# A change to a kernel

A Trainium2 kernel in raw Bass. Each change is traced through the code before it is run; then its result is given, and at the end why.

## The inputs

From the reference program:

~~~python
D_MODEL = 1024
BATCH = 1
SEQ = 1024
DEPTH = 1
CHUNK = 64
HEAD_DIM = 64
SB_HEADS = D_MODEL // 4 // HEAD_DIM
SB_WIDTH = SB_HEADS * HEAD_DIM
SB_BLOCK = 128
LRU_WIDTH = D_MODEL // 2
LRU_BLOCKS = 8
LRU_BLOCK_DIM = LRU_WIDTH // LRU_BLOCKS
LRU_C = 8.0
CONV_WIDTH = 4
SWA_HEADS = D_MODEL // 4 // HEAD_DIM
SWA_KV_HEADS = 2
SWA_GROUP = SWA_HEADS // SWA_KV_HEADS
SWA_WIDTH = SWA_HEADS * HEAD_DIM
SWA_KV_WIDTH = SWA_KV_HEADS * HEAD_DIM
WINDOW = 128
WINDOW_CHUNKS = WINDOW // CHUNK
REL_BUCKETS = 32
REL_MAX_DIST = 128
D_MIX = SB_WIDTH + LRU_WIDTH + SWA_WIDTH
D_IN = 3 * SB_WIDTH + 2 * LRU_WIDTH + SWA_WIDTH + 2 * SWA_KV_WIDTH
D_FF = 4 * D_MODEL
EPS = 1e-6
NEG_INF = -1e30
kernel_name = "hymba_style_sb_rglru_swa_encoder"
_drawn_inputs = setup_inputs
def setup_inputs(seed: int = 0) -> dict:
    key = jax.random.key(seed)
    ks = jax.random.split(key, 20)
    f32 = jnp.float32
    L = DEPTH
    def nrm(k, shape, scale):
        return jax.random.normal(k, shape, f32) * scale
    def gain(k, shape):
        return 1.0 + 0.05 * jax.random.normal(k, shape, f32)
    a0 = jax.random.uniform(ks[10], (L, LRU_WIDTH), f32, 0.9, 0.999)
    return {
        "x": jax.random.normal(ks[0], (BATCH, SEQ, D_MODEL), f32),
        "g_pre_mix": gain(ks[1], (L, D_MODEL)),
        "w_in": nrm(ks[2], (L, D_MODEL, D_IN), D_MODEL ** -0.5),
        "conv_w": nrm(ks[3], (L, CONV_WIDTH, LRU_WIDTH), CONV_WIDTH ** -0.5),
        "conv_b": nrm(ks[4], (L, LRU_WIDTH), 0.01),
        "lru_wa": nrm(ks[5], (L, LRU_BLOCKS, LRU_BLOCK_DIM, LRU_BLOCK_DIM), LRU_BLOCK_DIM ** -0.5),
        "lru_ba": nrm(ks[6], (L, LRU_WIDTH), 0.01),
        "lru_wx": nrm(ks[7], (L, LRU_BLOCKS, LRU_BLOCK_DIM, LRU_BLOCK_DIM), LRU_BLOCK_DIM ** -0.5),
        "lru_bx": nrm(ks[8], (L, LRU_WIDTH), 0.01),
        "lru_lambda": jnp.log(a0) - jnp.log1p(-a0),
        "swa_sinks": nrm(ks[9], (L, SWA_HEADS), 0.5),
        "rel_bias": nrm(ks[11], (REL_BUCKETS, SWA_HEADS), 0.5),
        "g_group": gain(ks[12], (L, D_MIX)),
        "w_out": nrm(ks[13], (L, D_MIX, D_MODEL), D_MIX ** -0.5),
        "g_post_mix": gain(ks[14], (L, D_MODEL)),
        "g_pre_mlp": gain(ks[15], (L, D_MODEL)),
        "w_ff_in": nrm(ks[16], (L, D_MODEL, D_FF), D_MODEL ** -0.5),
        "w_ff_out": nrm(ks[17], (L, D_FF, D_MODEL), D_FF ** -0.5),
        "g_post_mlp": gain(ks[18], (L, D_MODEL)),
    }
def setup_inputs(seed=0):
    import zlib
    import numpy as np
    out = dict(_drawn_inputs(seed))
    spreads = {}
    factors = {'lru_ba': 41.591, 'lru_bx': 29.392, 'swa_sinks': 200.0}
    for name, (base, spread) in spreads.items():
        noise = np.random.default_rng([zlib.crc32(name.encode()), seed]).standard_normal(out[name].shape)
        drawn = base * np.exp(spread * noise) if base else spread * noise
        out[name] = __import__('jax').numpy.asarray(drawn.astype(out[name].dtype))
    for name, factor in factors.items():
        out[name] = (out[name] * factor).astype(out[name].dtype)
    return out
~~~

## The kernel

This version passes the check below. Parts that the changes do not touch are left out, as marked.

~~~python
import math
from contextlib import ExitStack
import numpy as np
import concourse.bass as bass
from concourse import mybir
F32 = mybir.dt.float32
F32R = mybir.dt.float32r
U32 = mybir.dt.uint32
ALU = mybir.AluOpType
ACT = mybir.ActivationFunctionType
AX_X = mybir.AxisListType.X
P = 128
BANK = 512
S = 1024
D = 1024
HEAD = 64
CHUNK = 64
DFF = 4 * D
# ... lines 19 to 23 left out
CONV_WIDTH = 4
SCALE = 1.0 / math.sqrt(HEAD)
GELU_C = 2.0 * math.sqrt(2.0 / math.pi)
TOK = S // P
KD = D // P
# ... lines 29 to 32 left out
OUT_K = 4
N_OUT = 4
FILL_BANKS = 13
FF_STEP = 512
N_STEPS = DFF // FF_STEP
# ... lines 38 to 48 left out
def encoder_layer(nc, x, g_pre_mix, w_in, conv_w, conv_b, lru_wa, lru_ba, lru_wx, lru_bx,
# ... lines 50 to 53 left out
    with ExitStack() as ctx:
        K = 1024
        base = (nc.sbuf_base + 31) // 32 * 32
        ACT_AT, W_AT, STAGE_AT, Y_AT, X_AT, WORK_AT, CONST_AT = (
# ... lines 58 to 68 left out
        act_hi = at("act_hi", [P, KD, S], ACT_AT, F32R)
        act_lo = at("act_lo", [P, KD, S], ACT_AT + 32 * K, F32R)
# ... lines 71 to 81 left out
        swa_p = at("swa_p", [P, 2, TOK, P], ACT_AT + 44 * K)
        swa_pt = at("swa_pt", [P, 2, TOK, P], ACT_AT + 52 * K)
        h_back = at("h_back", [P, TOK, D], ACT_AT)
# ... lines 85 to 90 left out
        f_hi = at("f_hi", [P, OUT_K, S], X_AT, F32R)
        f_lo = at("f_lo", [P, OUT_K, S], X_AT + 16 * K, F32R)
        relu = at("relu", [P, 2, S], X_AT + 32 * K)
        work = at("work", [P, 6, S], WORK_AT)
# ... lines 95 to 99 left out
        g_pre_mix_c = const("g_pre_mix_c", KD)
        g_pre_mlp_c = const("g_pre_mlp_c", KD)
        g_group_c = const("g_group_c", KD)
# ... lines 103 to 110 left out
        sink_c = const("sink_c", 4)
# ... lines 112 to 119 left out
        m_row = const("m_row", 2 * TOK)
        sink_e = const("sink_e", 2 * TOK)
        den = const("den", 2 * TOK)
        assert cursor[0] <= nc.sbuf_top
        gate_w = work[:, 5, :].rearrange("p (m c f) -> p m c f", m=2, c=LRU_TILES)
        onehot_c = work[0:REL_BUCKETS, 0, 0:REL_SPAN + 1]
        rel_row = work[0:4, 1, 0:REL_SPAN + 1]
        flip = work[0:CHUNK, 3, 0:P]
        rel_slide = work[0:CHUNK, 2, 0:4 * P].rearrange("p (h k) -> p h k", h=4)
# ... lines 129 to 139 left out
        sumsq_ready, rs0_ready, rstd_ready = (
            sem("sumsq_ready"), sem("rs0_ready"), sem("rstd_ready"))
# ... lines 142 to 152 left out
        win_scores, win_max, win_exp, win_probs = (
            sem("win_scores"), sem("win_max"), sem("win_exp"), sem("win_probs"))
# ... lines 155 to 167 left out
        y_ready, y_added = sem("y_ready"), sem("y_added")
        xb_loaded = [sem(f"xb_loaded{i}") for i in range(2)]
        rows_loaded, y_scaled, h_ready, h_stored = (
            sem("rows_loaded"), sem("y_scaled"), sem("h_ready"), sem("h_stored"))
        hid_ready, hid_relu, hid_hi, hid_lo = (
            sem("hid_ready"), sem("hid_relu"), sem("hid_hi"), sem("hid_lo"))
        h_loaded, out_scaled, out_ready, out_stored = (
            sem("h_loaded"), sem("out_scaled"), sem("out_ready"), sem("out_stored"))
# ... lines 176 to 187 left out
        cq_t = [y[:, 6, :], y[:, 7, :]]
        ck_t, cv_t = xr[:, 8, :], xr[:, 9, :]
        o_t = [work[:, 0, :], work[:, 1, :], *[xr[:, 4 + c, :] for c in range(LRU_TILES)],
               work[:, 2, :], work[:, 3, :]]
        def w_slot(t, slot, kind):
# ... lines 193 to 198 stand in the diff
            return TOK * (n if n <= 2 else 2 * n - 2)
        def tile_copied(g, n):
            return 4 * g + 3 + n
        def slot_free(eng, g, q=None, m=None):
            if q is None:
                if 2 <= g < N_IN + 2:
                    eng.wait_ge(proj_ready, 4 * (g - 1))
                elif g >= N_IN + 2:
                    eng.wait_ge(y_ready, banks_out(g - 1 - N_IN))
            elif m == 1:
                eng.wait_ge(y_ready, Y0 + 16 * q)
            elif m < 4:
                eng.wait_ge(hid_ready, 8 * q + 4 * (m - 1))
            else:
                eng.wait_ge(y_ready, Y0 + 16 * q + 8)
        SB = [(p, half, j, max(0, P * j - BANK * half))
              for p in range(2) for half in range(HALVES)
              for j in reversed(range(4 * (half + 1)))]
# ... lines 217 to 255 left out
        def _(sp):
# ... lines 257 to 270 left out
            for half in range(2):
                for i in range(4 * half, 4 * half + 4):
                    sp.dma_start(y[:, i, :], x[0, P * i:P * (i + 1), :])\
                        .then_inc(x_loaded[half], 16)
                load_in(half, w_in[0], IN_COLS[half])
            sp.dma_start(onehot_c, onehot).then_inc(consts_loaded, 16)
            sp.dma_start(rel_c[0:REL_BUCKETS, :], rel_bias).then_inc(consts_loaded, 16)
            with nc.allow_non_contiguous_dma(reason="small vectors of one element a partition"):
                for dst, src in ((g_pre_mlp_c, g_pre_mlp), (g_group_c, g_group)):
# ... lines 280 to 288 left out
            sp.dma_start(sink_c[:, :], swa_sinks.partition_broadcast(P))\
                .then_inc(consts_loaded, 16)
            sp.wait_ge(gate_w_zero, 1)
            for m, w in enumerate((lru_wa, lru_wx)):
# ... lines 293 to 309 left out
            for i in range(4):
                sp.dma_start(x_again[:, i, :], x[0, P * i:P * (i + 1), :])\
                    .then_inc(xb_loaded[0], 16)
            sp.wait_ge(mix_lo, KD)
            sp.wait_ge(grp_sq, KD)
            for i in range(4):
                sp.dma_start(work[:, i, :], x[0, P * (i + 4):P * (i + 5), :])\
                    .then_inc(xb_loaded[1], 16)
            sp.wait_ge(grp_var, 3)
            sp.dma_start(work[:, 4, :], g_post_mix.partition_broadcast(P)).then_inc(rows_loaded, 16)
            load_in(G0, w_ff_in[0], 0)
            load_in(G0 + 1, w_ff_in[0], GRANULE)
            for i in range(TOK):
                sp.wait_ge(h_ready, i + 1)
                sp.dma_start(h_dram[P * i:P * (i + 1), :], y[:, i, :]).then_inc(h_stored, 16)
            sp.wait_ge(h_ready, TOK)
            sp.wait_ge(rows_loaded, 16)
            sp.dma_start(work[:, 4, :], g_post_mlp.partition_broadcast(P)).then_inc(rows_loaded, 16)
            load_out(G0 + 2, w_ff_out[0], (0, 2 * P), 0)
            load_out(G0 + 3, w_ff_out[0], (0, 2 * P), 512)
            with sp.Fori(1, N_STEPS) as q:
# ... lines 331 to 337 left out
            sp.wait_ge(hid_ready, 8 * N_STEPS)
            sp.dma_start(h_back[:, :, :], h_dram.rearrange("(i p) d -> p i d", p=P))\
                .then_inc(h_loaded, 16)
            for i in range(TOK):
                sp.wait_ge(out_ready, i + 1)
# ... lines 343 to 346 left out
        def _(pool):
            n = [0]
            def after(ins):
                n[0] += 1
                ins.then_inc(pool_step, 1)
                pool.wait_ge(pool_step, n[0])
            after(nc.gpsimd.memset(ident[:, :], 0.0))
            after(nc.gpsimd.affine_select(out=ident[:, :], in_=ident[:, :], compare_op=ALU.not_equal,
# ... lines 355 to 359 left out
            after(nc.gpsimd.memset(flip, 0.0))
# ... lines 361 to 365 left out
            for c in range(LRU_TILES):
                g = xr[:, 4 + c, :]
                poly = work[:, 4, :]
# ... lines 369 to 371 left out
                after(nc.gpsimd.tensor_tensor(poly, g, g, ALU.mult))
                after(nc.gpsimd.tensor_scalar(poly, poly, 0.044715, 1.0, ALU.mult, ALU.add))
                nc.gpsimd.tensor_tensor(poly, poly, g, ALU.mult).then_inc(gelu_poly, 1)
            def sum_squares(grp, tiles):
                pool.wait_ge(grp_sq, sum(len(x) for x in GROUPS[:grp + 1]))
                while len(tiles) > 1:
                    for a, b in zip(tiles[0::2], tiles[1::2]):
                        ins = nc.gpsimd.tensor_tensor(a, a, b, ALU.add)
                        if len(tiles) > 2:
                            after(ins)
                    tiles = tiles[0::2]
                ins.then_inc(sq_summed, 1)
            sum_squares(0, [xr[:, c, :] for c in range(LRU_TILES)])
            pool.wait_ge(win_out, 4)
            after(nc.gpsimd.memset(neg_ones[:, :], -1.0))
# ... lines 387 to 398 left out
            for s, (p, half, j, c0) in enumerate(SB):
# ... lines 400 to 404 left out
                if s == 1:
                    sum_squares(1, [work[:, 4, :], work[:, 5, :]])
            weights_mask(len(SB) - 1)
            sum_squares(2, [work[:, 4, :], work[:, 5, :]])
            for i in range(TOK - 2):
                pool.wait_ge(xb_loaded[i // 4], 64)
                pool.wait_ge(y_scaled, i + 1)
                nc.gpsimd.tensor_tensor(y[:, i, :], y[:, i, :],
# ... lines 413 to 419 stand in the diff
        @block.tensor
        def _(pe):
            def three_passes(dst, stat, mov, first, last):
                nc.tensor.matmul(dst, stat[0], mov[0], start=first, stop=False)
                nc.tensor.matmul(dst, stat[0], mov[1], start=False, stop=False)
                return nc.tensor.matmul(dst, stat[1], mov[0], start=False, stop=last)
            def turn_inputs(first, half, ks=range(KD)):
                for k in ks:
                    t = KD * half + k
                    if k == 0 and first == 0:
                        pe.wait_ge(x_loaded[half], 64)
                    elif k == 0:
                        pe.wait_ge(h_ready, 4 * (half + 1))
                    if t >= 4:
                        pe.wait_ge(u_lo_ready, first + t - 3)
                    elif first:
                        pe.wait_ge(y_added, Y0 - 3 + t)
                    for i in range(4):
                        mm = nc.tensor.transpose(ps[:, 4 + t % 4, P * i:P * (i + 1)],
                                                 y[:, 4 * half + i, P * k:P * (k + 1)], ident[:, :])
                    mm.then_inc(xt_ready, 1)
            def feature_major(slot, n, half, last_inc, first=None, g=None):
                whi, wlo = w_slot(w_hi, slot, "in"), w_slot(w_lo, slot, "in")
                for k in range(KD):
                    if first is not None:
                        pe.wait_ge(u_lo_ready, first + KD * half + k + 1)
                        if k % 4 == 0:
                            pe.wait_ge(w_lo_ready, 2 * g + k // 4 + 1)
                    cols = slice(P * n, P * (n + 1))
                    toks = slice(BANK * half, BANK * (half + 1))
                    mm = three_passes(ps[:, 2 * n + half, :],
                                      (whi[:, k, cols], wlo[:, k, cols]),
                                      (act_hi[:, k, toks], act_lo[:, k, toks]),
                                      k == 0, k == KD - 1)
                mm.then_inc(last_inc, 1)
            def first_granule(first, g, inc):
                turn_inputs(first, 0)
                feature_major(g % 2, 0, 0, inc, first, g)
                turn_inputs(first, 1, range(4))
# ... lines 459 to 465 stand in the diff
                    mm = nc.tensor.matmul(ps[:, 6 + i // 4, P * (i % 4):P * (i % 4 + 1)],
                                          rstd[:, i:i + 1].to_broadcast([P, P]), ident[:, :],
                                          start=True, stop=True)
                mm.then_inc(rs_spread, 1)
                feature_major(g % 2, 1, 1, inc)
            def token_major(slot, a_hi, a_lo, s, ks, bank, first=0, last=OUT_K - 1):
                whi, wlo = w_slot(w_hi, slot, "out"), w_slot(w_lo, slot, "out")
                for k in ks:
                    toks = slice(P * s, P * (s + 1))
                    mm = three_passes(ps[:, bank, :],
                                      (a_hi[:, k, toks], a_lo[:, k, toks]),
                                      (whi[:, k, :], wlo[:, k, :]), k == first, k == last)
                return mm
            pe.wait_ge(flip_ready, 1)
            def gates(c):
# ... lines 481 to 486 left out
                for m in range(2):
                    for half in range(HALVES):
                        mm = nc.tensor.matmul(ps[:, 4 + 2 * m + half, :], gate_w[:, m, c, :],
                                              work[:, 0, BANK * half:BANK * (half + 1)],
# ... lines 491 to 496 left out
            for g in range(1, N_IN):
                pe.wait_ge(w_lo_ready, 2 * (g + 1))
                for half in range(HALVES):
                    for n in range(2):
                        pe.wait_ge(proj_copied, 4 * g + 2 * half + n - 3)
                        feature_major(g % 2, n, half, proj_ready)
                if g == 1:
                    pe.wait_ge(rel_back, 16)
                    pe.wait_ge(rel_copied, 1)
                    nc.tensor.matmul(ps[:, 5, :], flip, work[0:CHUNK, 2, 0:4 * P], start=True,
# ... lines 507 to 527 left out
            def window_scores(h):
                kv, qt = h // 2, cq_t[h % 2]
                rows = slice(HEAD * kv, HEAD * (kv + 1))
# ... lines 531 to 535 left out
                if h >= 2:
                    pe.wait_ge(win_max, h - 1)
# ... lines 538 to 547 left out
            def window_turn(h):
# ... lines 549 to 553 left out
                for i in range(TOK):
                    mm = nc.tensor.transpose(ps[:, 4 + i // 4, P * (i % 4):P * (i % 4 + 1)],
                                             swa_p[:, h % 2, i, :], ident[:, :])
# ... lines 557 to 583 left out
            def scores(s):
                p, half, j, c0 = SB[s]
                if s < 2:
                    pe.wait_ge(win_max, 4)
                else:
                    pe.wait_ge(w_raw, s - 1)
                for a in range(2):
                    rows = slice(HEAD * a, HEAD * (a + 1))
                    mm = nc.tensor.matmul(ps[:, 2 * (s % 2) + a, c0:],
                                          sk_t[p][rows, P * j:P * (j + 1)],
                                          sq_t[p][rows, BANK * half + c0:BANK * (half + 1)],
# ... lines 595 to 617 left out
            def weighted(s):
                p, half, j, c0 = SB[s]
# ... lines 620 to 632 left out
            def recurrent_out(n, ks=range(OUT_K)):
                g, s = divmod(n, TOK)
                if s == 0 and ks[0] == 0:
                    pe.wait_ge(w_lo_ready, 2 * (N_IN + g + 1))
                if ks[0]:
# ... lines 638 to 641 left out
                elif n < N_EARLY:
                    pe.wait_ge(y_added, n)
                elif n < N_EARLY + 4:
                    if n == N_EARLY:
                        pe.wait_ge(y_added, N_EARLY)
# ... lines 647 to 649 left out
                else:
                    pe.wait_ge(y_added, n - 3)
                mm = token_major((N_IN + g) % 2, f_hi, f_lo, s, ks, bank_out(n))
                if ks[-1] == OUT_K - 1:
# ... lines 654 to 656 left out
            for s in range(len(SB)):
# ... lines 658 to 666 left out
                if s == 2:
                    group_sums(1, 5, work[:, 4, :])
# ... lines 669 to 673 left out
            for g in range(2, N_OUT):
                slot = (N_IN + g) % 2
                pe.wait_ge(w_lo_ready, 2 * (N_IN + g + 1))
                for s in range(TOK):
                    n = banks_out(g) + 2 * s
                    if n == 2 * TOK:
                        pe.wait_ge(o_copied, 4)
                    for i, k in enumerate((2, 0)):
                        pe.wait_ge(mix_lo, 6 + 2 * i)
                        pe.wait_ge(y_added, n + i - 3)
                        token_major(slot, act_hi, act_lo, s, (k, k + 1), bank_out(n + i),
                                    first=k, last=k + 1).then_inc(y_ready, 1)
                    if g == 2 and s == 0:
                        group_sums(2, 0, work[:, 4, :])
            def mlp_step(q, first):
                for a in range(2):
                    g = G0 + 4 * q + a
                    if first and a == 0:
                        first_granule(2 * KD, G0, hid_ready)
                        continue
                    pe.wait_ge(w_lo_ready, 2 * (g + 1))
                    for half in range(HALVES):
                        for n in range(2):
                            pe.wait_ge(hid_relu, 4 * q + 2 * a + n - 1)
                            feature_major((G0 + a) % 2, n, half, hid_ready)
                for c in range(2):
# ... lines 700 to 702 left out
                    def bank_free(s):
                        pe.wait_ge(y_added, Y0 + 16 * q + 8 * c + s - 3)
                    if c == 0:
                        for s in range(2):
# ... lines 707 to 709 left out
                            token_major(slot, f_hi, f_lo, s, range(OUT_K - 1), 4 + s % 4)
                        pe.wait_ge(hid_lo, 4 * q + 4)
                        for s in range(2):
                            token_major(slot, f_hi, f_lo, s, [OUT_K - 1], 4 + s % 4)\
                                .then_inc(y_ready, 1)
                    for s in range(2 if c == 0 else 0, TOK):
                        bank_free(s)
                        token_major(slot, f_hi, f_lo, s, range(OUT_K), 4 + s % 4)\
                            .then_inc(y_ready, 1)
            mlp_step(0, True)
            with pe.Fori(1, N_STEPS) as q:
                mlp_step(q, False)
        @block.scalar
        def _(act):
            n_step = [0]
            def after(ins):
                n_step[0] += 1
                ins.then_inc(act_step, 1)
                act.wait_ge(act_step, n_step[0])
# ... lines 729 to 733 left out
                        .then_inc(w_hi_ready, 1)
            n_squares = [0]
            def squares(i, junk):
                if n_squares[0]:
                    act.wait_ge(sumsq_ready, n_squares[0])
# ... lines 739 to 749 stand in the diff
                    .then_inc(rs0_ready, 1)
            def spread_copy():
                act.wait_ge(rs_spread, spread_copy.n)
                nc.scalar.copy(rs_row[:, :], ps[:, 6:8, :].rearrange("p b n -> p (b n)"))\
                    .then_inc(rs_row_ready, 1)
                spread_copy.n += 1
            spread_copy.n = 1
            def group_rsqrt(grp):
                cols = slice(TOK * grp, TOK * (grp + 1))
                act.wait_ge(grp_var, grp + 1)
                after(nc.scalar.activation(ln_var[:, cols], var[:, cols], ACT.Ln))
                nc.scalar.activation(rs0[:, cols], ln_var[:, cols], ACT.Exp, scale=-0.5)\
                    .then_inc(grp_rs0, 1)
            def round_inputs(first, half, gain):
                for k in range(KD):
                    t = first + KD * half + k
                    act.wait_ge(xt_ready, t + 1)
                    nc.scalar.activation(act_hi[:, k, BANK * half:BANK * (half + 1)],
                                         ps[:, 4 + t % 4, :], ACT.Copy, scale=gain[:, k:k + 1])\
# ... lines 769 to 774 left out
            round_inputs(0, 0, g_pre_mix_c)
            split_hi(0, 0)
            act.wait_ge(eps_ready, 1)
            for i in range(4):
                squares(i, work[:, 4, :])
# ... lines 780 to 786 stand in the diff
            round_inputs(0, 1, g_pre_mix_c)
            spread_copy()
            split_hi(1, 1)
            def recurrent(c):
                a, b, cc, dd, poly = (work[:, 0, :], xr[:, c, :], work[:, 1, :], work[:, 2, :],
                                      work[:, 4, :])
                act.wait_ge(gates_ready, c + 1)
                nc.scalar.activation(b, ps[:, 4:6, :], ACT.Sigmoid,
                                     bias=ba_c[:, c:c + 1]).then_inc(gate_sig, 1)
# ... lines 796 to 800 left out
                nc.scalar.activation(cc, ps[:, 6:8, :], ACT.Sigmoid,
                                     bias=bx_c[:, c:c + 1]).then_inc(gate_sig, 1)
                act.wait_ge(gelu_poly, c + 1)
                nc.scalar.activation(poly, poly, ACT.Sigmoid, scale=GELU_C).then_inc(gelu_sig, 1)
                act.wait_ge(gate_sig, 2 * c + 2)
                nc.scalar.activation(dd, b, ACT.Tanh, scale=decay_c[:, c:c + 1])\
                    .then_inc(decay_ready, 1)
                act.wait_ge(decay_ready, 2 * c + 1)
                nc.scalar.activation(b, b, ACT.Exp, scale=neg_decay_c[:, c:c + 1])\
# ... lines 810 to 829 left out
            for b in range(4):
                nc.scalar.copy(vtok[:, 2 * b:2 * b + 2, :], ps[:, 4 + b, :]).then_inc(v_copied, 1)
            act.wait_ge(v_turned, 2)
            for b in range(2):
                nc.scalar.copy(cvtok[:, 4 * b:4 * b + 4, :], ps[:, 2 + b, :]).then_inc(v_copied, 1)
# ... lines 835 to 843 stand in the diff
            group_rsqrt(0)
            for h in range(4):
                act.wait_ge(win_turned, h + 1)
                if h >= 2:
                    act.wait_ge(win_out, h - 1)
# ... lines 849 to 856 left out
                nc.scalar.activation(f_hi[:, h, :], o_t[2 + h], ACT.Copy,
                                     scale=g_group_c[:, 2 + h:3 + h]).then_inc(mix_hi, 1)
            act.wait_ge(win_copied, 2)
            for n in range(2):
                nc.scalar.activation(work[:, 4 + n, :], o_t[6 + n], ACT.Square)\
                    .then_inc(grp_sq, 1)
            def weights_exp(s):
# ... lines 864 to 867 left out
                nc.scalar.activation(sb_w[:, s % 2, :, c0:],
                                     ps[:, 2 * (s % 2):2 * (s % 2) + 2, c0:], ACT.Exp)\
                    .then_inc(w_raw, 1)
            def round_group(k, at_k):
                nc.scalar.activation(act_hi[:, at_k, :], o_t[k], ACT.Copy,
                                     scale=g_group_c[:, k:k + 1]).then_inc(mix_hi, 1)
            def output_copy(s):
                p, half = SB[s][:2]
                act.wait_ge(pv_done, s + 1)
                nc.scalar.copy(o_t[p][:, BANK * half:BANK * (half + 1)], ps[:, 4, :])\
                    .then_inc(o_copied, 1)
            for s in range(len(SB)):
# ... lines 880 to 882 left out
                after(nc.scalar.activation(e, e, ACT.Exp))
                nc.scalar.activation(e, e, ACT.Ln, bias=1.0).then_inc(sp_ln, 1)
# ... lines 885 to 904 left out
                round_group(k, k)
            for n in range(2):
                nc.scalar.activation(work[:, 4 + n, :], o_t[n], ACT.Square).then_inc(grp_sq, 1)
            if SPLIT_STEP == len(SB):
                split_hi(N_IN + 2, N_IN % 2)
# ... lines 910 to 921 stand in the diff
            act.wait_ge(y_ready, Y0)
            round_inputs(2 * KD, 0, g_pre_mlp_c)
# ... lines 924 to 930 stand in the diff
                act.wait_ge(hid_relu, 4 * q + n + 1)
                act.wait_ge(y_ready, Y0 + 16 * q)
                nc.scalar.activation(f_hi[:, n, :], relu[:, n % 2, :], ACT.Square)\
                    .then_inc(hid_hi, 1)
            def mlp_step(q, last):
# ... lines 936 to 942 left out
                split_hi(g + 3, (G0 + 1) % 2, q, 3)
                if not last:
                    split_hi(g + 4, G0 % 2, q, 4)
            mlp_step(0, False)
            with act.Fori(1, N_STEPS - 1) as q:
# ... lines 948 to 958 stand in the diff
            def after(ins):
                n_step[0] += 1
                ins.then_inc(dve_step, 1)
                dve.wait_ge(dve_step, n_step[0])
            def split_lo(g, slot):
                for s in range(2):
                    dve.wait_ge(w_hi_ready, 2 * g + s + 1)
                    cols = slice(1024 * s, 1024 * (s + 1))
                    nc.vector.tensor_tensor(w_lo[:, slot, cols], stage[:, s, :],
                                            w_hi[:, slot, cols].bitcast(F32), ALU.subtract)\
                        .then_inc(w_lo_ready, 1)
            def newton(cols):
                v, r0, t, r = var[:, cols], rs0[:, cols], rs_t[:, cols], rstd[:, cols]
                after(nc.vector.tensor_tensor(t, r0, r0, ALU.mult))
                after(nc.vector.tensor_tensor(t, t, v, ALU.mult))
                after(nc.vector.tensor_scalar(t, t, -0.5, 1.5, ALU.mult, ALU.add))
                return nc.vector.tensor_tensor(r, r0, t, ALU.mult)
            def rsqrt(cols, ready):
                dve.wait_ge(rs0_ready, ready)
                after(nc.vector.tensor_scalar(var[:, cols], sumsq[:, cols], 1.0 / D, EPS,
                                              ALU.mult, ALU.add))
                newton(cols).then_inc(rstd_ready, 1)
                dve.wait_ge(rstd_ready, ready)
            def group_variance(grp, bank):
                cols = slice(TOK * grp, TOK * (grp + 1))
                dve.wait_ge(grp_sum, grp + 1)
                nc.vector.tensor_scalar(var[:, cols], ps[:, bank, 0:TOK],
                                        1.0 / (P * len(GROUPS[grp])), EPS, ALU.mult, ALU.add)\
                    .then_inc(grp_var, 1)
# ... lines 988 to 995 stand in the diff
                    nc.vector.scalar_tensor_tensor(
                        out=act_lo[:, k, toks], in0=ps[:, 4 + t % 4, :], scalar=gain[:, k:k + 1],
                        in1=act_hi[:, k, toks].bitcast(F32), op0=ALU.mult, op1=ALU.subtract)\
                        .then_inc(u_lo_ready, 1)
            dve.wait_ge(gain_loaded, 16)
            rest_inputs(0, 0, g_pre_mix_c)
# ... lines 1002 to 1005 left out
            after(nc.vector.tensor_scalar(decay_c[:, :], lam_c[:, :], -1.0, 0.0, ALU.mult, ALU.max))
            rsqrt(slice(0, TOK), 1)
            dve.wait_ge(lam_ln, 1)
            after(nc.vector.tensor_tensor(decay_c[:, :], decay_c[:, :], lam_t[:, :], ALU.add))
            after(nc.vector.tensor_scalar(neg_decay_c[:, :], decay_c[:, :], -LRU_C, None, ALU.mult))
            nc.vector.tensor_scalar(decay_c[:, :], decay_c[:, :], LRU_C, None,
                                    ALU.mult).then_inc(lam_done, 1)
            rest_inputs(0, 1, g_pre_mix_c)
            split_lo(1, 1)
            dve.wait_ge(rs_row_ready, 1)
            def convolution(c):
                a, r = work[:, 0, :], xr[:, c, :]
# ... lines 1018 to 1024 left out
                ins = nc.vector.tensor_scalar(a, r, tap(CONV_WIDTH - 1), conv_b_c[:, c:c + 1],
                                              ALU.mult, ALU.add)
                for lag in range(1, CONV_WIDTH):
                    after(ins)
                    ins = nc.vector.scalar_tensor_tensor(
                        out=a[:, lag:], in0=r[:, 0:S - lag], scalar=tap(CONV_WIDTH - 1 - lag),
                        in1=a[:, lag:], op0=ALU.mult, op1=ALU.add)
                ins.then_inc(conv_ready, 1)
            def recurrent_input(c):
                a, b, cc, dd, e = (work[:, 0, :], xr[:, c, :], work[:, 1, :], work[:, 2, :],
                                   work[:, 3, :])
                dve.wait_ge(gate_sig, 2 * c + 2)
                after(nc.vector.tensor_tensor(cc, cc, a, ALU.mult))
                dve.wait_ge(decay_ready, 2 * c + 2)
                after(nc.vector.tensor_tensor(e, b, b, ALU.mult))
                nc.vector.scalar_tensor_tensor(out=dd, in0=e, scalar=1.0, in1=dd, op0=ALU.add,
                                               op1=ALU.mult).then_inc(one_minus, 1)
            def recurrent_scan(c):
                a, b, cc, dd, poly = (work[:, 0, :], xr[:, c, :], work[:, 1, :], work[:, 2, :],
                                      work[:, 4, :])
                gate = xr[:, 4 + c, :]
                dve.wait_ge(gelu_sig, c + 1)
                nc.vector.tensor_tensor(gate, gate, poly, ALU.mult).then_inc(gelu_used, 1)
                dve.wait_ge(root_ready, c + 1)
                after(nc.vector.tensor_tensor(dd, dd, cc, ALU.mult))
                after(nc.vector.tensor_tensor_scan(a, b, dd, 0.0, ALU.mult, ALU.add))
                dve.wait_ge(gelu_used, c + 1)
                nc.vector.tensor_tensor(gate, gate, a, ALU.mult).then_inc(lru_done, 1)
            def copy_scaled(g, half, n):
                dve.wait_ge(proj_ready, 4 * g + 2 * half + n + 1)
                toks = slice(BANK * half, BANK * (half + 1))
                src = ps[:, 2 * n + half, :]
                scale = SCALE if g in (4, 7) else 1.0
                if g < 7 or g == 8:
                    parts = [(proj_tile(g, n)[:, toks], slice(0, P))]
                else:
                    rows = slice(HEAD * n, HEAD * (n + 1))
                    parts = [(cq_t[0][rows, toks], slice(0, HEAD)),
                             (cq_t[1][rows, toks], slice(HEAD, P))]
                for dst, rows in parts:
                    ins = nc.vector.scalar_tensor_tensor(out=dst, in0=src[rows, :], scalar=scale,
                                                         in1=rs_row[rows, toks], op0=ALU.mult,
                                                         op1=ALU.mult)
                ins.then_inc(proj_copied, 1)
# ... lines 1069 to 1088 left out
            def window_max(h):
                b = h % 2
                s = swa_p[:, b]
                m = m_row[:, TOK * b:TOK * (b + 1)]
# ... lines 1093 to 1095 left out
                band = bias_band[:, P * h:P * (h + 1)].unsqueeze(1)
# ... lines 1097 to 1099 left out
                    dve.wait_ge(band_copied, 1)
                nc.vector.memset(s[0:CHUNK, 0, 0:CHUNK], NEG_INF)
                nc.vector.tensor_tensor(s[0:CHUNK, 0, CHUNK:P], scores[0:CHUNK, 0, CHUNK:P],
                                        band[0:CHUNK, 0, CHUNK:P], ALU.add)
                nc.vector.tensor_tensor(s[CHUNK:P, 0, :], scores[CHUNK:P, 0, :],
                                        band[CHUNK:P, 0, :], ALU.add)
# ... lines 1106 to 1120 stand in the diff
                                        ALU.mult).then_inc(win_probs, 1)
            def rest_group(n, k, hi, lo, at_k):
                dve.wait_ge(mix_hi, n + 1)
                nc.vector.scalar_tensor_tensor(
# ... lines 1125 to 1130 stand in the diff
            group_variance(0, 4)
            window_norm(0)
            group_rsqrt(0)
# ... lines 1134 to 1143 stand in the diff
                nc.vector.tensor_scalar(sb_e[:, s % 2, :, c0:].bitcast(U32),
                                        ps[:, 2 * (s % 2):2 * (s % 2) + 2, c0:].bitcast(U32),
                                        SIGN, None, ALU.bitwise_or).then_inc(z_abs, 1)
            def recurrent_row(n):
                g, s = divmod(n, TOK)
                dve.wait_ge(y_ready, n + 1)
                dst = (y_early if s < 4 else y)[:, s, BANK * g:BANK * (g + 1)]
# ... lines 1151 to 1157 stand in the diff
                    dve.wait_ge(carry_ready, carries(s - 2))
                    dve.wait_ge(expo_ready, s - 1)
                nc.vector.scalar_tensor_tensor(
                    out=sb_l[:, s % 2, :, c0:], in0=ps[:, 2 * (s % 2):2 * (s % 2) + 2, c0:],
                    scalar=0.0, in1=sb_e[:, s % 2, :, c0:], op0=ALU.max, op1=ALU.add)\
                    .then_inc(log_raw, 1)
                if not first_of_chain(s):
# ... lines 1165 to 1168 left out
                    nc.vector.tensor_tensor(z, z, sb_carry[:, :, c1:], ALU.add)\
# ... lines 1170 to 1180 left out
                if s in MIX_STEPS:
                    n = MIX_STEPS.index(s)
                    rest_group(4 + n, 6 + n, act_hi, act_lo, 2 + n)
            left = list(range(early(len(SB) - 1), 2 * TOK))
            for k in range(2):
                recurrent_row(left.pop(0))
                rest_group(6 + k, k, act_hi, act_lo, k)
            for n in left:
                recurrent_row(n)
            if SPLIT_STEP == len(SB):
                split_lo(N_IN + 2, N_IN % 2)
            def scaled_row(i, row_g, inc):
                row = y[:, i, :]
# ... lines 1194 to 1203 stand in the diff
                    for grp in (1, 2):
                        n = banks_out(g) + 2 * s + grp - 1
                        dve.wait_ge(y_ready, n + 1)
                        if grp == 2 or s >= 4:
                            dve.wait_ge(y_added, n)
                        if g == 2 and s == 0 and grp == 2:
                            group_variance(2, 0)
                            group_rsqrt(2)
                        nc.vector.scalar_tensor_tensor(
                            out=y[:, s, cols], in0=ps[:, bank_out(n), :],
                            scalar=rstd[:, TOK * grp + s:TOK * grp + s + 1],
                            in1=(y_early if grp == 1 and s < 4 else y)[:, s, cols],
                            op0=ALU.mult, op1=ALU.add).then_inc(y_added, 1)
# ... lines 1217 to 1235 stand in the diff
            def hidden(q, n, start):
                b = n % 2
                dve.wait_ge(hid_ready, 8 * q + 4 * (n // 2) + 3 + n % 2)
                if not (start and n < 2):
                    dve.wait_ge(hid_hi, 4 * q + n - 1)
                    dve.wait_ge(hid_lo, 4 * q + n - 1)
                nc.vector.scalar_tensor_tensor(
                    out=relu[:, b, :], in0=ps[:, 2 * b:2 * b + 2, :].rearrange("p b n -> p (b n)"),
                    scalar=0.0, in1=rs_row[:, :], op0=ALU.max, op1=ALU.mult).then_inc(hid_relu, 1)
                dve.wait_ge(hid_relu, 4 * q + n + 1)
                nc.vector.tensor_tensor(f_sq[:, b, :], relu[:, b, :], relu[:, b, :], ALU.mult)\
# ... lines 1247 to 1249 left out
                nc.vector.tensor_tensor(f_lo[:, n, :], f_sq[:, b, :],
                                        f_hi[:, n, :].bitcast(F32), ALU.subtract)\
                    .then_inc(hid_lo, 1)
            def add_y(q, c, s, start):
                cols = slice(BANK * c, BANK * (c + 1))
                dve.wait_ge(y_ready, Y0 + 16 * q + 8 * c + s + 1)
                if start:
                    nc.vector.tensor_copy(y[:, s, cols], ps[:, 4 + s % 4, :])\
                        .then_inc(y_added, 1)
                else:
                    nc.vector.tensor_tensor(y[:, s, cols], ps[:, 4 + s % 4, :], y[:, s, cols],
                                            ALU.add).then_inc(y_added, 1)
            def mlp_step(q, start=False, last=False):
# ... lines 1263 to 1269 left out
                split_lo(g + 3, (G0 + 1) % 2)
                for s in range(TOK):
                    add_y(q, 0, s, start)
                if not last:
                    split_lo(g + 4, G0 % 2)
# ... lines 1275 to 1287 stand in the diff
def kernel(**inputs):
    import concourse.bacc as bacc
    from concourse.bass_utils import run_bass_kernel_spmd
    nc = bacc.Bacc("TRN2", target_bir_lowering=False, num_devices=1)
    arrays, args = {}, []
# ... lines 1293 to 1301 left out
~~~

## The check

Each version is built for the chip and then run in the instruction-level simulator with its race detector on. The run must end, and the outputs must be finite and agree with the reference within bounds. A version can fail by a data race, a semaphore race, a deadlock, NaN or inf, wrong values, a read of memory that it has not written, or a refusal by the build. The simulator fills memory that was never written with NaN and refuses most reads of bytes that still belong to an earlier tile. The race detector takes semaphore waits and drains, with what follows from them, as order. Queue order serves between TensorE's matmuls and transposes, except in the row-tile case below; on another engine it does not order a compute instruction's write after an earlier compute instruction's read, whatever the distance. It also counts as data races, when nothing orders them, two engines on one PSUM bank and 32-partition quadrant, reads included; two matmuls from different row tiles of one tiling mode into one bank and quadrant; and two Pool instructions in which different Q7 cores both read or both write the same 16 partitions, the cores being counted from each operand's start partition. A wait on an engine's compute instruction covers its earlier compute instructions. Most reads of SBUF or PSUM bytes last written under another tensor's name are refused, padding included.

## Change 1, to the kernel above

~~~diff
--- before.py
+++ after.py
@@ -193,6 +193,8 @@
             v = t[:, slot, :]
             return (v.rearrange("p (k n) -> p k n", k=KD) if kind == "in"
                     else v.rearrange("p (k n) -> p k n", k=OUT_K))
+        TILE_SETS = ((0, 1), (2, 3), (4, 5), (6,), (7,))
+        N_SETS = len(TILE_SETS)
         GROUPS = ((2, 3, 4, 5), (6, 7), (0, 1))
         Y0 = 6 * TOK
         def banks_out(n):
@@ -413,7 +415,7 @@
                                         x_again[:, i, :] if i < 4 else work[:, i - 4, :],
                                         ALU.add).then_inc(h_ready, 1)
             pool.wait_ge(h_loaded, 16)
-            for i in range(TOK):
+            for i in range(TOK - 2):
                 pool.wait_ge(out_scaled, i + 1)
                 nc.gpsimd.tensor_tensor(y[:, i, :], y[:, i, :], h_back[:, i, :], ALU.add)\
                     .then_inc(out_ready, 1)
@@ -459,7 +461,7 @@
                 feature_major(g % 2, 1, 0, inc)
                 turn_inputs(first, 1, range(4, KD))
                 feature_major(g % 2, 0, 1, inc, first, g)
-                pe.wait_ge(rstd_ready, 1 if first == 0 else 6)
+                pe.wait_ge(rstd_ready, 1 if first == 0 else 2 + N_SETS)
                 if first == 0:
                     pe.wait_ge(tables_ready, 1)
                 for i in range(TOK):
@@ -739,11 +741,11 @@
                 n_squares[0] += 1
                 nc.scalar.activation(junk, y[:, i, :], ACT.Square,
                                      accum_out=sumsq[:, i:i + 1]).then_inc(sumsq_ready, 1)
-            def first_rsqrt(cols, ready):
+            def first_rsqrt(cols, used):
                 act.wait_ge(sumsq_ready, n_squares[0])
-                if n_squares[0] > TOK:
-                    act.wait_ge(rs0_ready, ready - 1)
-                    act.wait_ge(rstd_ready, ready - 1)
+                if used:
+                    act.wait_ge(rs0_ready, used)
+                    act.wait_ge(rstd_ready, used)
                 after(nc.scalar.activation(ln_var[:, cols], sumsq[:, cols], ACT.Ln,
                                            scale=1.0 / D, bias=eps_c[:, :]))
                 nc.scalar.activation(rs0[:, cols], ln_var[:, cols], ACT.Exp, scale=-0.5)\
@@ -780,7 +782,7 @@
             act.wait_ge(x_loaded[1], 64)
             for i in range(4, TOK):
                 squares(i, work[:, 4, :])
-            first_rsqrt(slice(0, TOK), 1)
+            first_rsqrt(slice(0, TOK), 0)
             act.wait_ge(lam_abs, 1)
             after(nc.scalar.activation(lam_t[:, :], lam_t[:, :], ACT.Exp))
             nc.scalar.activation(lam_t[:, :], lam_t[:, :], ACT.Ln, bias=1.0).then_inc(lam_ln, 1)
@@ -835,9 +837,13 @@
             def window_exp(h):
                 b = h % 2
                 act.wait_ge(win_max, h + 1)
-                nc.scalar.activation(swa_p[:, b], swa_p[:, b], ACT.Exp).then_inc(win_exp, 1)
+                for i in range(TOK):
+                    ins = nc.scalar.activation(swa_p[:, b, i, :], swa_p[:, b, i, :], ACT.Exp,
+                                               bias=m_row[:, TOK * b + i:TOK * b + i + 1],
+                                               accum_out=den[:, TOK * b + i:TOK * b + i + 1])
+                ins.then_inc(win_exp, 1)
                 nc.scalar.activation(sink_e[:, TOK * b:TOK * (b + 1)],
-                                     m_row[:, TOK * b:TOK * (b + 1)], ACT.Exp, scale=-1.0,
+                                     m_row[:, TOK * b:TOK * (b + 1)], ACT.Exp,
                                      bias=sink_c[:, h:h + 1]).then_inc(win_exp, 1)
             window_exp(0)
             window_exp(1)
@@ -910,12 +916,12 @@
             group_rsqrt(2)
             split_hi(N_IN + 3, (N_IN + 1) % 2)
             split_hi(G0, G0 % 2)
-            for j in range(4):
-                act.wait_ge(y_added, banks_out(3) + 4 * (j + 1))
-                for i in (2 * j, 2 * j + 1):
+            for j, tiles in enumerate(TILE_SETS):
+                act.wait_ge(y_added, banks_out(3) + 2 * (tiles[-1] + 1))
+                for i in tiles:
                     squares(i, work[:, 5, :])
-                first_rsqrt(slice(2 * j, 2 * j + 2), 2 + j)
-                if j >= 2:
+                first_rsqrt(slice(tiles[0], tiles[-1] + 1), 1)
+                if j in (2, 3):
                     for i in (2 * j - 4, 2 * j - 3):
                         act.wait_ge(h_ready, i + 1)
                         squares(i, work[:, 5, :])
@@ -924,7 +930,7 @@
             for i in range(4, TOK):
                 act.wait_ge(h_ready, i + 1)
                 squares(i, work[:, 5, :])
-            first_rsqrt(slice(0, TOK), 6)
+            first_rsqrt(slice(0, TOK), 1 + N_SETS)
             round_inputs(2 * KD, 1, g_pre_mlp_c)
             spread_copy()
             def hidden(q, n):
@@ -948,11 +954,11 @@
                 mlp_step(q, False)
             mlp_step(N_STEPS - 1, True)
             act.wait_ge(hid_ready, 8 * N_STEPS)
-            for j in range(4):
-                act.wait_ge(y_added, Y0 + 16 * (N_STEPS - 1) + 8 + 2 * (j + 1))
-                for i in (2 * j, 2 * j + 1):
+            for j, tiles in enumerate(TILE_SETS):
+                act.wait_ge(y_added, Y0 + 16 * (N_STEPS - 1) + 8 + tiles[-1] + 1)
+                for i in tiles:
                     squares(i, junk_tail[:, :])
-                first_rsqrt(slice(2 * j, 2 * j + 2), 7 + j)
+                first_rsqrt(slice(tiles[0], tiles[-1] + 1), 2 + N_SETS)
         @block.vector
         def _(dve):
             n_step = [0]
@@ -988,8 +994,8 @@
             def group_rsqrt(grp):
                 dve.wait_ge(grp_rs0, grp + 1)
                 after(newton(slice(TOK * grp, TOK * (grp + 1))))
-            def rest_inputs(first, half, gain):
-                for k in range(KD):
+            def rest_inputs(first, half, gain, ks=range(KD)):
+                for k in ks:
                     t = first + KD * half + k
                     dve.wait_ge(u_hi_ready, t + 1)
                     toks = slice(BANK * half, BANK * (half + 1))
@@ -1106,15 +1112,13 @@
                 after(nc.vector.tensor_tensor(s[:, 1:, :], scores[:, 1:, :],
                                               band.to_broadcast([P, TOK - 1, P]), ALU.add))
                 after(nc.vector.tensor_reduce(m, s, AX_X, ALU.max))
-                after(nc.vector.tensor_scalar(m, m, sink_c[:, h:h + 1], None, ALU.max))
-                nc.vector.tensor_tensor(s, s, m.unsqueeze(2).to_broadcast([P, TOK, P]),
-                                        ALU.subtract).then_inc(win_max, 1)
+                nc.vector.tensor_scalar(m, m, sink_c[:, h:h + 1], -1.0, ALU.max, ALU.mult)\
+                    .then_inc(win_max, 1)
             def window_norm(h):
                 b = h % 2
                 s = swa_p[:, b]
                 d = den[:, TOK * b:TOK * (b + 1)]
                 dve.wait_ge(win_exp, 2 * h + 2)
-                after(nc.vector.tensor_reduce(d, s, AX_X, ALU.add))
                 after(nc.vector.tensor_tensor(d, d, sink_e[:, TOK * b:TOK * (b + 1)], ALU.add))
                 after(nc.vector.reciprocal(d, d))
                 nc.vector.tensor_tensor(s, s, d.unsqueeze(2).to_broadcast([P, TOK, P]),
@@ -1125,6 +1129,8 @@
                     out=lo[:, at_k, :], in0=o_t[k], scalar=g_group_c[:, k:k + 1],
                     in1=hi[:, at_k, :].bitcast(F32), op0=ALU.mult, op1=ALU.subtract)\
                     .then_inc(mix_lo, 1)
+            def rest_recurrent(k):
+                rest_group(k, k + 2, f_hi, f_lo, k)
             window_max(0)
             shift_v()
             window_max(1)
@@ -1134,10 +1140,9 @@
             window_norm(1)
             for h in range(2, 4):
                 window_max(h)
-                rest_group(h - 2, h, f_hi, f_lo, h - 2)
+                rest_recurrent(h - 2)
             for h in range(2, 4):
                 window_norm(h)
-                rest_group(h, h + 2, f_hi, f_lo, h)
             def minus_abs(s):
                 c0 = SB[s][3]
                 dve.wait_ge(z_ready, s + 1)
@@ -1151,7 +1156,10 @@
                 nc.vector.tensor_scalar(dst, ps[:, bank_out(n), :], rstd[:, s:s + 1], None,
                                         ALU.mult).then_inc(y_added, 1)
             minus_abs(0)
+            rest_recurrent(2)
             for s in range(len(SB)):
+                if s == 1:
+                    rest_recurrent(3)
                 c0 = SB[s][3]
                 dve.wait_ge(sp_ln, s + 1)
                 if s >= 2:
@@ -1194,10 +1202,18 @@
                 nc.vector.scalar_tensor_tensor(out=row, in0=row, scalar=rstd[:, i:i + 1],
                                                in1=row_g, op0=ALU.mult, op1=ALU.mult)\
                     .then_inc(inc, 1)
-            def norm_pair(j, ready, inc):
-                rsqrt(slice(2 * j, 2 * j + 2), ready)
-                for i in (2 * j, 2 * j + 1):
+            def norm_set(j, first, inc):
+                tiles = TILE_SETS[j]
+                rsqrt(slice(tiles[0], tiles[-1] + 1), first + j)
+                for i in tiles:
                     scaled_row(i, work[:, 4, :], inc)
+            def norm_last(j, first, scaled, inc, residual):
+                i = TILE_SETS[j][0]
+                norm_set(j, first, scaled)
+                dve.wait_ge(scaled, i + 1)
+                dve.wait_ge(inc, i)
+                nc.vector.tensor_tensor(y[:, i, :], y[:, i, :], residual, ALU.add)\
+                    .then_inc(inc, 1)
             for g in range(2, N_OUT):
                 cols = slice(BANK * (g % 2), BANK * (g % 2 + 1))
                 for s in range(TOK):
@@ -1217,19 +1233,17 @@
                     if g == 3 and s % 2 and s > 1:
                         if s == 3:
                             dve.wait_ge(rows_loaded, 16)
-                        norm_pair(s // 2 - 1, s // 2 + 1, y_scaled)
+                        norm_set(s // 2 - 1, 2, y_scaled)
                     if g == 3 and s == 0:
                         split_lo(G0, G0 % 2)
                 if g == 2:
                     split_lo(N_IN + 3, (N_IN + 3) % 2)
-            norm_pair(3, 5, y_scaled)
-            dve.wait_ge(y_scaled, TOK)
-            dve.wait_ge(h_ready, TOK - 2)
-            for i in range(TOK - 2, TOK):
-                nc.vector.tensor_tensor(y[:, i, :], y[:, i, :], work[:, i - 4, :], ALU.add)\
-                    .then_inc(h_ready, 1)
-            rest_inputs(2 * KD, 0, g_pre_mlp_c)
-            rsqrt(slice(0, TOK), 6)
+            rest_inputs(2 * KD, 0, g_pre_mlp_c, range(4))
+            dve.wait_ge(xb_loaded[1], 64)
+            norm_last(3, 2, y_scaled, h_ready, work[:, 2, :])
+            rest_inputs(2 * KD, 0, g_pre_mlp_c, range(4, KD))
+            norm_last(4, 2, y_scaled, h_ready, work[:, 3, :])
+            rsqrt(slice(0, TOK), 2 + N_SETS)
             rest_inputs(2 * KD, 1, g_pre_mlp_c)
             dve.wait_ge(rs_row_ready, 2)
             dve.wait_ge(h_stored, 16 * TOK)
@@ -1275,13 +1289,15 @@
                 for s in range(TOK):
                     add_y(q, 1, s, start)
                     if last and s % 2 and s > 1:
-                        norm_pair(s // 2 - 1, 6 + s // 2, out_scaled)
+                        norm_set(s // 2 - 1, 3 + N_SETS, out_scaled)
             mlp_step(0, start=True)
             with dve.Fori(1, N_STEPS - 1) as q:
                 mlp_step(q)
             dve.wait_ge(rows_loaded, 32)
             mlp_step(N_STEPS - 1, last=True)
-            norm_pair(3, 10, out_scaled)
+            dve.wait_ge(h_loaded, 16)
+            for j in (3, 4):
+                norm_last(j, 3 + N_SETS, out_scaled, out_ready, h_back[:, j + 3, :])
 INPUTS = ["x", "g_pre_mix", "w_in", "conv_w", "conv_b", "lru_wa", "lru_ba", "lru_wx", "lru_bx",
           "lru_lambda", "swa_sinks", "rel_bias", "g_group", "w_out", "g_post_mix", "g_pre_mlp",
           "w_ff_in", "w_ff_out", "g_post_mlp"]
~~~

### Trace

**1. The hunks in order.**
- `TILE_SETS`, `N_SETS = 5`: index tables.
- Pool tail loop: tiles 0 to 5 only, increments `out_ready`.
- PE `rstd_ready` threshold: 6 becomes 7.
- `first_rsqrt(cols, used)`: waits on `rs0_ready` and `rstd_ready`.
- First call: `used` is 0.
- `window_exp`: eight Exp activations with `bias=m_row`, `accum_out=den`; the sink Exp loses `scale=-1.0`.
- ACT middle loop: five sets; final call gets 6.
- ACT tail loop: five sets, `used` is 7.
- `rest_inputs` takes `ks`.
- `window_max`: `m_row` now holds the negated maximum, and the subtract is gone. `window_norm`: the reduce is gone.
- `rest_recurrent` moves tiles 2 and 3 later.
- `norm_set`, `norm_last`; DVE adds the residual of tiles 6 and 7 at both ends, with `h_ready` and `out_ready`.

**2. Softmax algebra.** `m` becomes `max(m, sink) * -1`. Exp gives `exp(s + m_row)`, which is exp(s - max). The sink term is `exp(m_row + sink_c)` with scale 1, or exp(sink - max). Neither has a positive exponent beyond rounding, even with sinks scaled by 200. Entries at `NEG_INF` become 0. `den` is the row sum over 128 keys, and `window_norm` then adds `sink_e`. The result is the same quotient. The bias is `[P,1]` in SBUF, which ACTIVATE takes, and the accumulator output sums along the free dimension, as the Trainium skill says in "ScalarE activation tables". `squares` already uses it in overwriting form.

**3. Is `s` complete when ACT reads it?** The `s` writers precede the reduce, and `after(...tensor_reduce...)` precedes the `tensor_scalar` that carries `win_max`. ACT waits `win_max, h + 1`, which covers all of them. The eight Exps touch disjoint `[P,128]` slices and disjoint `den` columns, so no wait is owed between them. Scores in PSUM are read before `win_max`, so PE's release by that semaphore keeps its meaning.

**4. Reuse of `den`, `m_row`, `sink_e` for h=2.** These are buffer 0 again. DVE runs `window_norm(0)`, `window_norm(1)`, then `window_max(2)`. ACT writes `den` only after `win_max` 3, a later DVE instruction than norm 0's read. DVE overwrites `m_row[0:8]` only after norm 0 waited `win_exp` 2, the sink Exp of h=0, whose wait covers the eight Exps too. For h=3 norm 1 waited 4. `ins.then_inc` plus the sink increment still gives two per head: norm 3 waits 8 and gets it.

**5. Moved recurrent remainders.** DVE now does norm 2, norm 3, `minus_abs(0)`, `rest_recurrent(2)`, step 0, `rest_recurrent(3)`. The waits are `mix_hi` 3 and 4. ACT supplies these in its window loop, from `win_turned` 3 and 4, which depend on norms already issued. The `mix_lo` order stays 0,1,2,3 provided no member of `MIX_STEPS` is 0. Could PE need `mix_lo` 4 before `scores(0)` or `scores(1)`? The waits in `recurrent_out` and the fill schedule are left out, as is `MIX_STEPS`; nothing printed shows such a cycle. Source overlap: `f_lo` starts 16 KiB above `f_hi`, whose four tiles are 4 KiB each. If `xr` begins there too, `f_lo[:, k]` lies on exactly `xr[:, 4+k]`, an elementwise in-place write. The address of `xr` is not printed.

**6. Counters of the RMS norms.** `rs0_ready`: the first call gives 1; sets 0 to 4 give 2 to 6; the full call gives 7; tail sets give 8 to 12. DVE waits 1, `2 + j` (2 to 6), `2 + N_SETS` = 7, `3 + N_SETS + j` (8 to 12). `rstd_ready` follows the same numbers. PE's 7 is the full one. ACT's `used` values 1, 6 and 7 each name the phase before.

**7. Weaker waits in ACT's sets.** Set 1 now waits 1 instead of 2. Sets write disjoint columns of `ln_var` and `rs0`: 0:2, 2:4, 4:6, 6:7, 7:8. Does `group_rsqrt(0)`, which used columns 0:8, conflict? ACT first waits `y_added` 36, produced by DVE long after it waited `grp_rs0` 1 and used `rs0`, so both reads are ordered.

**8. Middle loop, by hand.** `banks_out(3)` is 32. Set 0 waits 36, set 2 waits 44, set 3 waits 46, set 4 waits 48, the last being `Y0`. DVE at s=3 needs `rs0_ready` 2 (36, reached at s=1); at s=7 it needs 4 (44, reached at s=5). After set 2 ACT waits `h_ready` 1 and 2, from Pool after `norm_set(0)`; after set 3 it waits 3 and 4, from `norm_set(1)`. DVE gets to both without more from ACT. Rewriting `sumsq[:, 0:4]` follows `h_ready`, hence follows DVE's `var` reads.

**9. Does the new DVE order lock?** The first four `rest_inputs` need `u_hi_ready` 17 to 20. ACT gives them after set 4, with PE transposes needing `h_ready` 4 and `y_added` up to 48. All are available. `norm_last(3)` needs `rs0_ready` 5, `y_scaled` 7 and `h_ready` 6; Pool gives 6 after `norm_set(2)`. Transposes 4 to 7 need `u_lo_ready` 17 to 20, already given. The second four remainders follow, then `norm_last(4)` gives `rstd_ready` 6 and `h_ready` 8. PE's second half waits `h_ready` 8; ACT's full call waits 6. Then DVE gets 7. No cycle.

**10. Residual and shared increments.** Tile 6 was loaded in `work[:, 2, :]`, tile 7 in `work[:, 3, :]`; DVE waits `xb_loaded[1], 64`. The add waits `y_scaled, i + 1`, so its read of the scaled row is ordered. Pool stops at 6 and DVE waits 6 before its own increment, so no threshold can be met by a different order. SP reloads `work[:, 4, :]` only after `h_ready` 8, behind `scaled_row(7)`.

**11. Overwriting `rstd` and `act_lo`.** The full `rsqrt` writes `rstd[:, 0:8]` after `y_scaled` 8 was waited. `act_lo` is written behind `u_hi_ready`, behind ACT's `y_ready, Y0`, so PE has finished with it.

**12. Tail.** Set j waits `y_added` up to Y0+112+8+8; tile 6 needs the seventh addition, tile 7 the eighth. DVE does sets 0 to 2 inside the loop, then sets 3 and 4. `h_back[:, j + 3, :]` is tile 6 then 7, behind `h_loaded` 16. `out_ready` waits 6 then 7, Pool having produced six. ACT's squares read `y[:, 6, :]` before `rs0_ready` 11, and scaling follows that.

**13. Weighing.** All printed dependencies close. The riskiest new access is ACT's accumulator write into `den`, ordered by `act.wait_ge(win_max, h + 1)` and `dve.wait_ge(win_exp, 2 * h + 2)`. The remaining doubt is the unseen fill schedule around `rest_recurrent(3)`. The forecast is a pass.

Verdict before the run: it passes the check (chance of passing: 85 in 100).

### Result

The version passed the check.

## Why change 1 passed

A near version deadlocked:

~~~text
DeadlockException: Deadlock detected!
simulate(): machine quiescent with 43 timeline(s) still parked — deadlock:
  core 0 I-229: parked on SemWait { wait: SyncWait { sync_type: semaphore, id: 179, ant_name: Some("h_ready"), wait_mode: sem_ge_imm, wait_value: Some(7), wait_reg: None }, receive_overhead_ns: 0 }
  core 0 I-2565: parked on SemWait { wait: SyncWait { sync_type: semaphore, id: 129, ant_name: Some("u_lo_ready"), wait_mode: sem_ge_imm, wait_value: Some(17), wait_reg: None }, receive_overhead_ns: 29 }
~~~

From that version to this one:

~~~diff
--- before.py
+++ after.py
@@ -742,9 +742,9 @@
                 nc.scalar.activation(junk, y[:, i, :], ACT.Square,
                                      accum_out=sumsq[:, i:i + 1]).then_inc(sumsq_ready, 1)
-            def first_rsqrt(cols, ready):
+            def first_rsqrt(cols, used):
                 act.wait_ge(sumsq_ready, n_squares[0])
-                if n_squares[0] > TOK:
-                    act.wait_ge(rs0_ready, ready - 1)
-                    act.wait_ge(rstd_ready, ready - 1)
+                if used:
+                    act.wait_ge(rs0_ready, used)
+                    act.wait_ge(rstd_ready, used)
                 after(nc.scalar.activation(ln_var[:, cols], sumsq[:, cols], ACT.Ln,
                                            scale=1.0 / D, bias=eps_c[:, :]))
@@ -783,5 +783,5 @@
             for i in range(4, TOK):
                 squares(i, work[:, 4, :])
-            first_rsqrt(slice(0, TOK), 1)
+            first_rsqrt(slice(0, TOK), 0)
             act.wait_ge(lam_abs, 1)
             after(nc.scalar.activation(lam_t[:, :], lam_t[:, :], ACT.Exp))
@@ -921,5 +921,5 @@
                 for i in tiles:
                     squares(i, work[:, 5, :])
-                first_rsqrt(slice(tiles[0], tiles[-1] + 1), 2 + j)
+                first_rsqrt(slice(tiles[0], tiles[-1] + 1), 1)
                 if j in (2, 3):
                     for i in (2 * j - 4, 2 * j - 3):
@@ -931,5 +931,5 @@
                 act.wait_ge(h_ready, i + 1)
                 squares(i, work[:, 5, :])
-            first_rsqrt(slice(0, TOK), 2 + N_SETS)
+            first_rsqrt(slice(0, TOK), 1 + N_SETS)
             round_inputs(2 * KD, 1, g_pre_mlp_c)
             spread_copy()
@@ -959,5 +959,5 @@
                 for i in tiles:
                     squares(i, junk_tail[:, :])
-                first_rsqrt(slice(tiles[0], tiles[-1] + 1), 3 + N_SETS + j)
+                first_rsqrt(slice(tiles[0], tiles[-1] + 1), 2 + N_SETS)
         @block.vector
         def _(dve):
~~~

The riskiest place is the new DVE order before the MLP: `rest_inputs(2 * KD, 0, g_pre_mlp_c, range(4))` now precedes `norm_last(3, ...)`, the source of `rstd_ready` 5. The remainders need `u_hi_ready` 17 to 20, which ACT gives in `round_inputs(2 * KD, 0, ...)`, after all five `first_rsqrt` calls.

In the passing version each set passes `used` = 1, so set 4 waits only for `rs0_ready` and `rstd_ready` 1. ACT reaches `round_inputs`, and no cycle forms. The sets write disjoint columns of `ln_var` and `rs0`, so the weaker wait loses no order between them.

The near version called `first_rsqrt(..., 2 + j)` and waited `ready - 1`. At j = 4 that is `rstd_ready` 5. ACT waits for set 3's Newton step, while DVE stands before it at `u_hi_ready` 17, which only ACT can give. The message agrees with that cycle: `u_lo_ready` 17 is PE's wait at t = 4 (`first + t - 3`), and `h_ready` 7 is the tile that `norm_last(3)` would release, likely SP's store wait. Both are downstream; the message does not print the ACT and DVE waits, which follow from the code. The deciding rule, that an engine's queue stands at an unmet wait, is in the code's `wait_ge` order.

On a chip. No chip run of this version is shown, and a pass in the simulator leaves that open.

The trace in hindsight. The forecast was right. Steps 6, 7 and 9 decided it: step 6 recounts `rs0_ready` and `rstd_ready`, step 7 shows why waiting for 1 is enough, and step 9 walks the DVE order to "No cycle". Step 9 says `u_hi_ready` 17 to 20 come after set 4, but does not say there that set 4 itself waits only for `rstd_ready` 1; that is the line the cycle turns on, and steps 6 and 7 supply it. Step 5 rested on left-out lines: `MIX_STEPS`, the fill schedule and the address of `xr`. The pass settles in the simulator the doubt about a cycle or race there.

To carry over. When a consumer engine's work is moved ahead of the instruction that raises a semaphore, check each wait on that semaphore in the engine feeding the moved work, and whether its threshold names the last real user of the bytes or merely the previous item in the sequence.
